# A change to a kernel

A Trainium2 kernel in raw Bass. Each change is traced through the code before it is run; then its result is given, and at the end why.

## The inputs

From the reference program:

~~~python
D_MODEL = 1024
BATCH = 1
SEQ = 1024
DEPTH = 1
D_MIX = D_MODEL
SB_HEAD_DIM = 64
D_SB = D_MIX // 2
SB_HEADS = D_SB // SB_HEAD_DIM
BLOCK_Q = 128
D_LRU = D_MIX // 4
LRU_BLOCKS = 4
LRU_BLOCK = D_LRU // LRU_BLOCKS
LRU_CONV_WIDTH = 4
LRU_C = 8.0
D_CONF = D_MIX // 4
CONF_CONV_WIDTH = 31
D_IN = 3 * D_SB + 2 * D_LRU + 2 * D_CONF
N_GROUPS = 4
EXPERTS_PER_GROUP = 8
N_EXPERTS = N_GROUPS * EXPERTS_PER_GROUP
TOP_K_FINE = 2
D_EXPERT = D_MODEL // 2
MOE_BLOCK = 256
EPS = 1e-6
DEPTH_2 = 2
GRID_W = 64
CTX_LEN = 256
DEEPNORM_ALPHA = (2 * DEPTH_2) ** 0.25
DEEPNORM_BETA = (8 * DEPTH_2) ** -0.25
LN_EPS = 1e-6
N_EVEN = (DEPTH_2 + 1) // 2
N_ODD = DEPTH_2 // 2
GLA_HEADS = 4
GLA_DK = 64
GLA_DV = 128
GLA_QK_W = GLA_HEADS * GLA_DK
GLA_V_W = GLA_HEADS * GLA_DV
GLA_GATE_RANK = 16
GLA_TAU = 16.0
GLA_CHUNK = 64
MLA_HEADS = 8
MLA_NOPE = 64
MLA_ROPE = 32
MLA_V = 64
MLA_Q_RANK = 256
MLA_KV_RANK = 128
MLA_V_W = MLA_HEADS * MLA_V
MLA_SCALE = (MLA_NOPE + MLA_ROPE) ** -0.5
def setup_inputs(seed=0):
    out = dict(first_inputs(seed))
    for name, value in second_inputs(seed + 1).items():
        if name != "x":
            out[name + "_2"] = value
    return out
def setup_inputs(seed=0):
    import zlib
    import numpy as np
    out = dict(_drawn_inputs(seed))
    spreads = {}
    factors = {'k_norm_g': 2.785,
     'lru_ba': 8.0,
     'lru_bx': 6.201,
     'conf_ln_b': 4.255,
     'conf_pw_b': 2.903,
     'ctx_2': 8.0,
     'c_ctx_2': 4.153,
     'ada_b_2': 5.148,
     'gla_b_2': 8.0,
     'gla_norm_g_2': 8.0,
     'mla_q_norm_g_2': 8.0,
     'mla_w_uq_2': 6.905,
     'mla_kv_norm_g_2': 8.0,
     'sgu_b_2': 4.841}
    for name, (base, spread) in spreads.items():
        noise = np.random.default_rng([zlib.crc32(name.encode()), seed]).standard_normal(out[name].shape)
        drawn = base * np.exp(spread * noise) if base else spread * noise
        out[name] = jnp.asarray(drawn.astype(out[name].dtype))
    for name, factor in factors.items():
        out[name] = (out[name] * factor).astype(out[name].dtype)
    return out
~~~

## The kernel

This version passes the check below. Parts that the changes do not touch are left out, as marked.

~~~python
from contextlib import ExitStack
import concourse.bass as bass
from concourse import mybir
F32 = mybir.dt.float32
F32R = mybir.dt.float32r
I32 = mybir.dt.int32
U32 = mybir.dt.uint32
ALU = mybir.AluOpType
ACT = mybir.ActivationFunctionType
AX = mybir.AxisListType.X
ADD, SUB, MUL, MAX, MIN = ALU.add, ALU.subtract, ALU.mult, ALU.max, ALU.min
EPS = 1e-6
# ... lines 13 to 16 left out
    def up(self, *key):
        self.n += self.step
        assert not Signal.settled or self.count[key] == self.n, (self.sem, key)
        self.count[key] = self.n
        return self.sem, self.step
    def at(self, *key):
        return self.sem, self.count[key] if Signal.settled else self.count.get(key, 0)
# ... lines 24 to 26 left out
    def up(self, *key):
        return self.base.up(self.stage, *key)
    def at(self, *key):
        return self.base.at(self.stage, *key)
# ... lines 31 to 39 left out
class On:
    def __init__(self, e):
        self.e, self.had = e, {}
    def wait_ge(self, sem, value):
        if value > self.had.get(id(sem), 0):
            self.had[id(sem)] = value
            self.e.wait_ge(sem, value)
    def then(self, ins, sig, *key):
        ins.then_inc(*sig.up(*key))
        self.wait_ge(*sig.at(*key))
class Ring:
    def __init__(self, banks):
        self.banks, self.bank, self.before, self.empty = banks, {}, {}, {}
        self.start()
    def start(self):
        self.at, self.held = {}, {}
    def take(self, key, order):
        n = self.at.get(order, 0)
        self.at[order] = n + 1
        return self.take_bank(key, order[n % len(order)])
    def take_bank(self, key, b):
        self.bank[key] = b
        self.before[key] = self.held.get(b)
# ... lines 63 to 74 left out
NT = 8
# ... lines 76 to 86 left out
def constants():
# ... lines 88 to 91 left out
    parts = {
# ... lines 93 to 124 left out
def build(nc, A, out):
    constants_at = {}
    at = 0
# ... lines 128 to 132 left out
    NC = at
    ctx = ExitStack()
    with ctx:
        MEM = ctx.enter_context(nc.sbuf_tensor("mem", [128, 401 * K4 // 2], F32))
        mem_at = nc.sbuf_base - 401 * K4 * 2
        CS = ctx.enter_context(nc.sbuf_tensor("cst", [128, NC - 256], F32))
# ... lines 139 to 143 left out
        def sig(name, step=1):
            sigs.append(Signal(ctx.enter_context(nc.semaphore(name)), step))
            return sigs[-1]
        def load(name):
            return sig(name, 16)
# ... lines 149 to 165 left out
        def cst(name):
            o, n = constants_at[name]
            return CS[:, o:o + n]
# ... lines 169 to 180 left out
        ALL = (0, 1, 2, 3, 4, 5, 6, 7)
        def take(p, *key, order=ALL):
            ps = PB.take(key, order)
            for count in PB.emptied(*key):
                p.wait_ge(*count)
            return ps
# ... lines 187 to 205 left out
        class Pieces:
# ... lines 207 to 216 left out
            def rows(self, kb, srcs, R, n):
                w = R // 2 * n
                hi, lo = [], []
                for q in range(2):
                    h, l = self.halves(kb, w, q)
                    for r in range(R // 2):
                        hi.append(h[:, r * n:r * n + n])
                        lo.append(l[:, r * n:r * n + n])
                return Two(hi, lo)
# ... lines 226 to 232 left out
            def fetch(self, p, i, *first, found=None):
# ... lines 234 to 238 left out
                for j, (src, o, m) in enumerate(srcs):
                    p.e.dma_start(mem(self.raw(i), [R, n])[:, :, o:o + m], found if src is None else src
                                  ).then_inc(*self.loads[kb].up(self.name, i, j))
            def raw(self, i):
                kb, _, R, n = self.pieces[i]
# ... lines 244 to 246 left out
            def landed(self, i):
                kb, srcs, _, _ = self.pieces[i]
                return self.loads[kb].at(self.name, i, len(srcs) - 1)
            def split_scalar(self, p, i):
                kb, _, R, n = self.pieces[i]
                w = R // 2 * n
                p.wait_ge(*self.landed(i))
                for q in range(2):
                    h, _ = self.halves(kb, w, q)
                    p.e.activation(h, mem(self.raw(i), [R * n])[:, w * q:w * q + w], ACT.Copy).then_inc(*self.hi_done.up(i, q))
            def split_vector(self, p, i):
                kb, _, R, n = self.pieces[i]
                w = R // 2 * n
                p.wait_ge(*self.landed(i))
                for q in range(2):
                    h, l = self.halves(kb, w, q)
                    p.wait_ge(*self.hi_done.at(i, q))
                    p.e.tensor_tensor(l, mem(self.raw(i), [R * n])[:, w * q:w * q + w], h.bitcast(F32), SUB
                                      ).then_inc(*self.lo_done.up(i, q))
# ... lines 266 to 290 left out
        class Turned:
# ... lines 292 to 300 left out
            def part(self, q):
                if isinstance(q, tuple):
                    return q
                return range(self.n) if q is None else range(self.g * q, min(self.g * q + self.g, self.n))
# ... lines 305 to 310 left out
            def stats_vector(self, p, arrived, q=None):
                for i in self.part(q):
                    for count in arrived(i):
                        p.wait_ge(*count)
                    bn_row(p, self.dve, i, self.get(i))
                self.mean_square_vector(p, q)
            def mean_square_vector(self, p, q=None):
                a, b = self.part(q)[0], self.part(q)[-1] + 1
# ... lines 319 to 322 left out
            def stats_scalar(self, p, q=None):
                a, b = self.part(q)[0], self.part(q)[-1] + 1
                if not self.center:
                    p.wait_ge(*self.dve.at("ms", q))
                    src = sq8[:, a:b]
                else:
                    p.wait_ge(*self.dve.at("mv", b - 1))
                    src = mvv[:, a:b, 1]
                rsqrt(p, rs8[:, a:b], src, 1, self.act, "rs", q).then_inc(*self.act.up("rs", q))
            def center_vector(self, p, q=None):
                a, b = self.part(q)[0], self.part(q)[-1] + 1
                p.wait_ge(*self.act.at("rs", q))
                p.e.scalar_tensor_tensor(nb8[:, a:b], mvv[:, a:b, 0], -1.0, rs8[:, a:b], MUL, MUL).then_inc(*self.dve.up("nb", q))
            def norm_vector(self, p, q=None):
                if self.center:
                    p.wait_ge(*self.dve.at("nb", q))
                p.wait_ge(*self.act.at("rs", q))
                for i in [i for i in self.part(q) if i % 2]:
                    self.place_free(p, i)
                    if self.center:
                        o = p.e.tensor_scalar(self.tmp[i], self.get(i), rs8[:, i:i + 1], nb8[:, i:i + 1], MUL, ADD)
                    else:
                        o = p.e.tensor_scalar(self.tmp[i], self.get(i), rs8[:, i:i + 1], None, MUL)
                    o.then_inc(*self.dve.up("norm", i))
            def norm_scalar(self, p, q=None):
                if self.center:
                    p.wait_ge(*self.dve.at("nb", q))
                p.wait_ge(*self.act.at("rs", q))
                for i in [i for i in self.part(q) if i % 2 == 0]:
                    self.place_free(p, i)
                    if self.center:
                        o = p.e.activation(self.tmp[i], self.get(i), ACT.Identity, scale=rs8[:, i:i + 1], bias=nb8[:, i:i + 1])
                    else:
                        o = p.e.activation(self.tmp[i], self.get(i), ACT.Copy, scale=rs8[:, i:i + 1])
                    o.then_inc(*self.act.up("norm", i))
            def blocks(self, half=None, cs=range(8)):
                return [(q, c, min(self.g, self.n - self.g * q)) for q in range((self.n + self.g - 1) // self.g) for c in cs
                        if half in (None, q)]
            def turn_tensor(self, p, half=None, cs=range(8), order=ALL):
                for q, c, m in self.blocks(half, cs):
                    ps = take(p, self.name, q, c, order=order)
                    for j in range(m):
                        i = self.g * q + j
# ... lines 366 to 371 stand in the diff
                    src, h = PB.ps(self.name, q, c)[:, 0:128 * m], self.dst.hi[c][:, s_]
                    p.wait_ge(*self.pe.at(q, c))
# ... lines 374 to 387 left out
            def split_vector(self, p, half=None, cs=range(8)):
                p.wait_ge(*self.dve.at("norm", self.part(half)[-1] // 2 * 2 + 1 if self.n > 1 else 0))
                for q, c, m in self.blocks(half, cs):
                    s_ = slice(128 * self.g * q, 128 * self.g * q + 128 * m)
                    src, h, l = PB.ps(self.name, q, c)[:, 0:128 * m], self.dst.hi[c][:, s_], self.dst.lo[c][:, s_]
                    if self.shift is not None and self.by_vector(q, c):
                        self.mod_vector(p, q, c, m)
                    p.wait_ge(*self.act.at("hi", q, c))
                    if self.shift is None:
                        o = p.e.scalar_tensor_tensor(l, src, self.scale[:, c:c + 1], h.bitcast(F32), MUL, SUB)
                    else:
                        o = p.e.tensor_tensor(l, src, h.bitcast(F32), SUB)
# ... lines 400 to 405 stand in the diff
        rows = mem(150, [256])
        ct = small(94)
# ... lines 408 to 414 left out
        def tap(j, r):
            return ctv[:, j, r:r + 1]
# ... lines 417 to 427 stand in the diff
            p.e.dma_start(rows[0:31, :], A["conf_dw_w"][0]).then_inc(*columns_in.up("dw"))
            for r, nm in enumerate(("conf_dw_b", "conf_ln_g", "conf_ln_b", "conf_pw_b")):
                p.e.dma_start(rows[31 + r:32 + r, :], A[nm]).then_inc(*columns_in.up(nm))
            p.e.dma_start(rows[35:39, :], A["lru_conv_w"][0]).then_inc(*columns_in.up("cw"))
            for r, nm in enumerate(("lru_conv_b", "lru_ba", "lru_bx", "lru_lambda")):
                p.e.dma_start(rows[39 + r:40 + r, :], A[nm]).then_inc(*columns_in.up(nm))
            p.e.dma_start(rows[43:47, :], A["out_norm_g"][0].rearrange("(m n) -> m n", m=4)).then_inc(*columns_in.up("all"))
# ... lines 435 to 441 left out
        def rows_tensor(p):
            p.wait_ge(*columns_in.at("all"))
            ps = take(p, "rows")
            for j in range(2):
                last = p.e.transpose(ps[:, 47 * j:47 * j + 47], rows[0:47, 128 * j:128 * j + 128], cst("ident")[0:47, 0:47])
            last.then_inc(*pro_pe.up("rows"))
        def rows_vector(p):
            p.wait_ge(*pro_pe.at("rows"))
            p.e.tensor_copy(ct, PB.ps("rows")[:, 0:94]).then_inc(*pro_dve.up("ct"))
            PB.frees(("rows",), pro_dve.at("ct"))
        HT2 = two_rows(32, 0, T)
        XIN = [mem(112 + 4 * i, [D]) for i in range(NT)]
        n1 = Turned("norm1", NT, lambda i: XIN[i], False, HT2, g1, None)
# ... lines 455 to 462 stand in the diff
            WI.split_scalar(p, 1)
            n1.stats_scalar(p, 1)
# ... lines 465 to 472 stand in the diff
            n1.stats_vector(p, lambda i: [x_in[i].at("x")], 1)
            WI.split_vector(p, 1)
            n1.norm_vector(p, 1)
        QK = mem(112, [8, T])
        VH = [rounded(TB + 2 * i, 512) for i in range(NT)]
        VL = [rounded(80 + 2 * i, 512) for i in range(NT)]
# ... lines 479 to 489 left out
        in_pe, in_act, in_dve = sig("in_pe"), sig("in_act"), sig("in_dve")
        lru_pe, lru_act, lru_dve = sig("lru_pe"), sig("lru_act"), sig("lru_dve")
        conf_pe, conf_act, conf_dve, pw_in = sig("conf_pe"), sig("conf_act"), sig("conf_dve"), load("pw_in")
# ... lines 493 to 495 left out
        def run(steps, n=1):
            for _ in range(n):
                next(steps, None)
        def project_sync(p):
            for i in range(1, 8):
                WI.fetch(p, i)
# ... lines 502 to 511 stand in the diff
                    first_gate_tensor(p)
                else:
                    p.wait_ge(*n1.half_there(half))
# ... lines 515 to 526 left out
            for k, (e, half) in enumerate(QKT):
# ... lines 528 to 531 left out
                for _ in range(2):
# ... lines 533 to 541 left out
            for i in range(NT):
# ... lines 543 to 549 left out
        def first_gate_tensor(p):
            ps = take(p, "cg", 0, 0)
            for c in range(8):
                p.wait_ge(*n1.dve.at("lo", 0, c))
# ... lines 554 to 560 left out
        def project_scalar(p, lru, conf):
            for k, (j, half) in enumerate(CU):
                if k == 1:
                    n1.split_scalar(p, 1)
# ... lines 565 to 810 left out
        def conf_vector(p):
            p.wait_ge(*pro_pool.at("up"))
            p.wait_ge(*n1.pe.at(1, 7))
# ... lines 814 to 844 left out
        def conf_pool(p):
            p.wait_ge(*pro_pe.at("rows"))
# ... lines 847 to 850 left out
        DV, DVD = mem(96, [NT, 512]), mem(TB, [NT, 512])
# ... lines 852 to 865 left out
        def attention_sync(p):
# ... lines 867 to 879 left out
            for i in range(NT):
                if i == 6:
                    p.wait_ge(*wo_dve.at(1))
                p.e.dma_start(X[:, i, :], xs[:, i, :]).then_inc(*x_in[i].up("again"))
# ... lines 884 to 941 left out
        def weighted_tensor(p, s):
# ... lines 943 to 950 left out
            for kb in range(2 * g + 2):
                parts = [(DV, 0, 256)] if kb < 2 * g else [(DVD, 0, 128), (DV, 128, 128)] if kb == 2 * g else [(DVD, 128, 128)]
# ... lines 953 to 974 left out
        def attention_scalar(p, conf):
# ... lines 976 to 978 left out
            p.e.activation(STEP[:, 383:384], cst("ident")[:, 127:128], ACT.Copy).then_inc(*at_act.up("step"))
# ... lines 980 to 1170 left out
        def w_out_vector(p):
# ... lines 1172 to 1180 left out
            for i in range(NT):
                p.wait_ge(*x_in[i].at("again"))
                for q in range(2):
                    s_ = slice(512 * q, 512 * q + 512)
                    p.wait_ge(*wo_pe.at(i, q))
                    p.e.tensor_tensor(X[:, i, s_], PB.ps("wo", i, q), X[:, i, s_], ADD).then_inc(*wo_dve.up("x", i, q))
# ... lines 1187 to 1276 left out
        def ada_tensor(p, i0, i1):
            for i in range(i0, i1):
                g, k = 1 + i // 4, i % 4
                ps = take_bank(p, 4 + g, "ada", g) if k == 0 else PB.ps("ada", g)
                if k == 0:
                    p.wait_ge(*ada_act.at("silu"))
                    ada_bias(p, ps, g, 1)
                p.wait_ge(*ada_slot(i).at("ada", i, 1))
                for h in range(2):
                    for j in range(4):
                        last = mm(p, ps[32 * j:32 * j + 32, 0:384], SCPS[1][:, 2 * k + h, :],
                                  mem(ADA_AT[i][h], [1536])[:, 384 * j:384 * j + 384], False, k == 3 and h == 1)
                last.then_inc(*ada_pe.up(i))
# ... lines 1290 to 1376 left out
        def rows_turned_tensor(p, q, order):
            for c in range(8):
                ps = take(p, "h2", q, c, order=order)
                for j in range(4):
                    p.wait_ge(*n2_dve.at("h", 4 * q + j))
                    last = p.e.transpose(ps[:, 128 * j:128 * j + 128], H2[4 * q + j][:, c::8], cst("ident"))
# ... lines 1383 to 1392 left out
        def norm2_tensor(p):
# ... lines 1394 to 1396 left out
            for i in range(NT):
                q, h, j = i // 4, i % 4 // 2, i // 4 * 2 + i % 2
                p.wait_ge(*n2_act.at("logits", q))
                ps = PB.ps("tokens", h) if j else take(p, "tokens", h, order=FEW)
# ... lines 1401 to 1407 stand in the diff
            for s in shape:
                n *= s
# ... lines 1410 to 1419 left out
        rt_pe, rt_act, rt_dve = sig("rt_pe"), sig("rt_act"), sig("rt_dve")
        L = tmp(8, 36)
# ... lines 1422 to 1424 left out
        x4, x1, x2 = tmp(8), tmp(8), tmp(8)
        mc, ec, oc, sc, wg_ = tmp(8), tmp(8, 4), tmp(8, 4), tmp(8), tmp(8)
        mask, pen, LM = tmp(8, 32), tmp(8, 32), tmp(8, 32)
        m1, m2, o1, o2 = tmp(8), tmp(8), tmp(8, 32), tmp(8, 32)
        G1, G2 = small(8), small(8)
        e2, s2 = tmp(8), tmp(8)
        OO, PR, TOT = whole_numbers(8, 32), whole_numbers(8, 32), whole_numbers(32)
        BELOW, EVERY = rounded(59, 256)[:, 0:128], rounded(59, 256)[:, 128:256]
        NV, NVI, CN, ON, BO = tmp(32), tmp(32), tmp(32), tmp(32), tmp(32)
        PO, OV, PS_ = tmp(8, 32), tmp(8, 32), tmp(8, 2)
        EB, EF = tmp(15, 32), tmp(16)
        EI = small(16).bitcast(I32)
        EVEN = NBLK + NBLK % 2
        RANK, KEY, SPARE, CAPS = tmp(32), tmp(32), tmp(32), tmp(32)
        RIVAL = mem(60, [32, 32])
        ORDER = small(32 - HEADS).bitcast(I32)
        SLOT, BLK, RH, SL = tmp(16), tmp(16), rounded(56, 16 * EVEN).rearrange("p (a b) -> p a b", a=16), \
            rounded(34.5, 2048).rearrange("p (a b) -> p a b", a=16)
        ROW, TOK = tmp(NBLK), tmp(NBLK)
# ... lines 1444 to 1448 left out
            p.then(p.e.tensor_tensor(o, o, iota, ADD), rt_dve, "at", *key)
# ... lines 1450 to 1455 left out
        def router_vector(p):
# ... lines 1457 to 1522 left out
            for i in range(4):
                s_ = slice(4 * i, 4 * i + 4)
                e.tensor_tensor(SL[:, s_, :], cst("iota").unsqueeze(1).broadcast_to([128, 4, 128]),
                                SLOT[:, s_].unsqueeze(2).broadcast_to([128, 4, 128]), ALU.is_equal).then_inc(*rt_dve.up("in slot", i))
# ... lines 1527 to 1544 left out
        def order_vector(p):
            e = p.e
            p.then(e.tensor_tensor(RIVAL, KEY.unsqueeze(1).broadcast_to([128, 32, 32]),
                                   cst("iota")[:, 0:32].unsqueeze(2).broadcast_to([128, 32, 32]), ALU.is_equal), rt_dve, "whose place")
            p.then(e.tensor_tensor(RIVAL, RIVAL, cst("iota")[:, 0:32].unsqueeze(1).broadcast_to([128, 32, 32]), MUL), rt_dve, "expert there")
# ... lines 1550 to 1556 stand in the diff
            p.then(p.e.scalar_tensor_tensor(ROW, ps, -1.0, ROW, ADD, ADD), rt_dve, "row")
            PB.frees(("tab",), rt_dve.at("row"))
# ... lines 1559 to 1565 stand in the diff
            p.e.activation(ec, ec, ACT.Exp).then_inc(*rt_act.up("ec"))
            p.wait_ge(*rt_dve.at("d2"))
# ... lines 1568 to 1619 left out
        WE = Pieces("experts", pieces, slot_in)
# ... lines 1621 to 1629 left out
        rows_in = [load("rows0_in"), load("rows1_in")]
# ... lines 1631 to 1634 left out
        def experts_sync(p):
            first = {0: [ada_pe.at(9), h2_rest_out.at(7), n2_pe.at("t", 1, 7)], 1: [ada_pe.at(10)], 2: [ada_pe.at(11)], 3: [ada_pe.at(8)], 4: [n2_pe.at("logits", 1)], 5: [n2_pe.at("logits", 1), ada_out.at(3)], 6: [ada_pe.at(7)]}
            whose = {r: r for r in range(HEADS)}
            for i in range(len(pieces)):
# ... lines 1639 to 1648 left out
                if i == len(pieces) // 2:
                    p.wait_ge(*rt_dve.at("rows"))
# ... lines 1651 to 1653 left out
        def gather(p, n):
# ... lines 1655 to 1658 left out
            p.e.indirect_dma_start(out=XGB[k], out_offset=None, in_=h2d,
                                   in_offset=bass.IndirectOffsetOnAxis(ap=TAB[:, BLOCK_AT[n]:BLOCK_AT[n] + 1].bitcast(U32), axis=0),
                                   bounds_check=T - 1, oob_is_err=False).then_inc(*rows_in[k].up(n))
        def scatter(p, n):
            k = n % 2
            p.wait_ge(*rt_dve.at("rows"))
# ... lines 1665 to 1695 left out
        def turn_tensor(p, n):
            k = n % 2
            p.wait_ge(*rows_in[k].at(n))
            for q in range(2):
                ps = take_bank(p, q, "x", n, q)
                for c in range(4):
                    last = p.e.transpose(ps[:, 128 * c:128 * c + 128], XGB[k][:, 4 * q + c::8], cst("ident"))
                last.then_inc(*moe_pe.up("x", n, q))
# ... lines 1704 to 1709 left out
        def block_products(p, n, ps, x, xf, mine, c, s_, first, end):
# ... lines 1711 to 1713 left out
            for m, i in enumerate(mine):
                r = slice(64 * m, 64 * m + 64)
                _, _, R, w = pieces[i]
# ... lines 1717 to 1818 left out
        def down_scalar(p, n):
# ... lines 1820 to 1822 left out
            for o in range(2):
                p.wait_ge(*moe_pe.at("y", n, 1, o))
                p.e.activation(YBE[k][:, 512 * o:512 * o + 512], PB.ps("y", n, o), ACT.Copy).then_inc(*moe_act.up("y", n, o))
# ... lines 1826 to 1832 stand in the diff
                    context_stats_vector(p)
                product_vector(p, e, 1, (lambda: turn_vector(p, e + 1)) if e + 1 < NMB else None)
# ... lines 1835 to 1850 left out
        def product_vector(p, n, v, middle):
# ... lines 1852 to 1855 left out
            if v == 1:
# ... lines 1857 to 1866 left out
                if n == NMB - 1:
                    nC.norm_vector(p)
# ... lines 1869 to 1877 left out
        ov_pe, ov_act, ov_dve, ov_pool = sig("ov_pe"), sig("ov_act"), sig("ov_dve"), sig("ov_pool")
        ov_rows = [load("ov_rows0_in"), load("ov_rows1_in")]
        ov_w = [load("ov_gate_in"), load("ov_up_in"), load("ov_down_in")]
        ov_y = [load("ov_y0_out"), load("ov_y1_out")]
        OVW = [mem(72, [8, 512]), mem(126, [8, 512]), mem(88, [4, 1024])]
        XGO = [mem(188, [1024]), mem(142, [1024])]
        def overflow(p, name, body):
            p.wait_ge(*rt_dve.at("ei"))
            blocks = p.e.value_load(EI[0:1, 15:16], min_val=0, max_val=15)
# ... lines 1887 to 1998 left out
        def combine_sync(p):
            for i in range(NT + 3):
# ... lines 2001 to 2004 left out
                if i >= 3:
                    p.e.dma_start(x2d[i - 3], XC[i - 3]).then_inc(*x_in[i - 3].up("kept"))
# ... lines 2007 to 2019 left out
        def kept(p):
            for i in range(NT):
                p.wait_ge(*x_in[i].at("kept"))
# ... lines 2023 to 2062 left out
        def even_sync(p):
            combine_sync(p)
            WV.fetch(p, 2)
            for i in range(2):
                p.wait_ge(*x_in[i].at("kept"))
# ... lines 2068 to 2176 left out
        def values_by_chunks(p, tiles_, w, nrm, group, order, then=None):
# ... lines 2178 to 2788 left out
        def up_sync(p):
# ... lines 2790 to 2809 left out
            for i in range(NT):
                p.wait_ge(*x_in[i].at("kept"))
                p.e.dma_start(X[:, i, :], x2d[i]).then_inc(*x_in[i].up("x2"))
# ... lines 2813 to 3090 left out
        HI_Y = {60: 0, 61: 1, 62: 2, 63: 3, 64: 4, 65: 5, 67: 6}
        HI_W = {69: 0, 71: 1}
# ... lines 3093 to 3179 left out
        def latent_pool(p):
            up_done(p)
            for t, (hp, half, i) in enumerate(STEPS[:-1]):
                if i % 5:
# ... lines 3184 to 3188 left out
                    if i % 5 == 1:
                        if g == 15:
                            p.wait_ge(*ml_dve.at("y", 2, 1))
                        elif g >= 2:
# ... lines 3193 to 3195 left out
                        p.wait_ge(*ml_pool.at(t - 1))
                        a = sums
# ... lines 3198 to 3209 stand in the diff
                for q in order:
                    a, b = self.loads[q]
                    p.e.dma_start(self.W[:, a:b, :], self.wv[:, a:b, :]).then_inc(*self.w_in[q].up())
            def weights_there(self, p, j):
                for (a, b), arrived in zip(self.loads, self.w_in):
                    if a <= j < b:
                        p.wait_ge(*arrived.at())
            def rows_sync(self, p):
                l = self.layer
                ada_written(p)
                p.e.dma_start(self.G, ada_d[l, 0:1, 2048:3072].broadcast_to([128, 1024])).then_inc(*self.rows_in[0].up())
                p.e.dma_start(self.P1, A["post_ln_g_2"][l:l + 1, :].broadcast_to([128, 1024])).then_inc(*self.rows_in[1].up())
                p.e.dma_start(self.P2, A["post_ln_b_2"][l:l + 1, :].broadcast_to([128, 1024])).then_inc(*self.rows_in[2].up())
            def hi_y(self, p, j):
                p.e.activation(self.parts[0].hi[j], self.tile(j), ACT.Copy).then_inc(*self.act.up("y", j))
            def hi_w(self, p, j):
                self.weights_there(p, j)
                p.e.activation(self.parts[1].hi[j], self.W[:, j, :], ACT.Copy).then_inc(*self.act.up("w", j))
            def lo_y(self, p, j):
                y, _ = self.parts
                p.wait_ge(*self.act.at("y", j))
                p.e.tensor_tensor(y.lo[j], self.tile(j), y.hi[j].bitcast(F32), SUB).then_inc(*self.dve.up("y", j))
            def lo_w(self, p, j):
                _, w = self.parts
# ... lines 3234 to 3236 left out
            def split_scalar(self, p):
                self.before(p)
                for j in range(8):
                    if j not in self.made[0]:
                        self.hi_y(p, j)
                for j in range(8):
                    if j not in self.made[1]:
                        self.hi_w(p, j)
            def split_vector(self, p):
                self.before(p)
                for j in range(8):
                    if j not in self.made[0]:
                        self.lo_y(p, j)
                for j in range(8):
                    if j not in self.made[1]:
                        self.lo_w(p, j)
            def tensor3(self, p, order=(tuple(range(8)),), lead=0, end=NT, banks=ALL):
                y, w = self.parts
                both = sum(order, ())
                for tiles_, groups in ((range(lead), order), (range(lead, end), (both,))):
                    for i, n, js in [(i, 0, groups[0]) for i in tiles_] + [(i, 1, groups[1]) for i in tiles_ if len(groups) == 2]:
                        for q in range(2):
                            ps = PB.ps("post", self.layer, i, q) if n else take(p, "post", self.layer, i, q, order=banks)
# ... lines 3260 to 3266 left out
            def rounds3(self, p, tiles_, groups, banks, amid):
                y, w = self.parts
                for n, js in enumerate(groups):
                    for k, i in enumerate(tiles_):
                        for q in range(2):
                            ps = PB.ps("post", self.layer, i, q) if n else take_bank(p, banks[2 * k + q], "post", self.layer, i, q)
# ... lines 3273 to 3280 left out
            def scalar(self, p, beside=lambda i: None):
                for i in range(NT):
# ... lines 3283 to 3286 left out
                    for s_ in self.columns(i):
                        p.e.activation(self.x(i)[:, s_], self.x(i)[:, s_], ACT.Identity, scale=rs8[:, i:i + 1], bias=nb8[:, i:i + 1]
                                       ).then_inc(*self.act.up("x", i, s_.start))
                    beside(i)
            def columns(self, i):
                return [slice(0, 512), slice(512, 1024)] if i == NT - 1 else [slice(0, 1024)]
# ... lines 3293 to 3299 stand in the diff
                        p.wait_ge(*self.pe.at(i, q))
                        if i:
                            p.wait_ge(*self.dve.at("x", i - 1, q))
                        p.then(p.e.tensor_tensor(self.tmps[q], PB.ps("post", self.layer, i, q), self.G[:, s_], MUL), self.dve, "t", i, q)
                        PB.frees(("post", self.layer, i, q), self.dve.at("t", i, q))
                        p.e.scalar_tensor_tensor(self.x(i)[:, s_], self.x(i)[:, s_], float(4 ** 0.25), self.tmps[q], MUL, ADD
                                                 ).then_inc(*self.dve.up("x", i, q))
                    p.wait_ge(*self.dve.at("x", i, 1))
                    bn_row(p, self.dve, i, self.x(i))
# ... lines 3309 to 3315 stand in the diff
                    x = self.x(i)[:, s_]
# ... lines 3317 to 3335 stand in the diff
        def latent_done(p):
            p.wait_ge(*ml_dve.at("y", 3, 1))
            p.wait_ge(*ml_pe.at("pv", 79))
            p.wait_ge(*ml_pe.at("sum", 79))
            gla_done(p)
        post0 = Post("post0", 0, "even_w_out_2", mem(48, [8, 1024]), (112, 116, 122), [mem(163, [512]), mem(165, [512])],
# ... lines 3342 to 3348 stand in the diff
        FE, FO = mem(112, [4, 512]), mem(120, [4, 512])
        FA = [mem(186 + 2 * j, [511]) for j in range(2)]
# ... lines 3351 to 3354 left out
        x3d = nc.dram_tensor("x3d", [NT, 128, D], F32).ap()
        dft = [A["k_dft"][part].rearrange("(t p) k -> p t k", p=128) for part in range(2)]
        WD = Pieces("odd_w", wide(OS[0], OS[1], w_d, 1536) +
                    [piece(OS[(i + 2) % 3], w_d, c) for i, c in enumerate((0, 256, 1024, 1280, 2048, 2304, 512, 768))] +
                    [(OS[(part + 10) % 3], [(dft[part], 0, 256)], 4, 256) for part in range(2)], slot_in)
# ... lines 3360 to 3363 left out
        nO = Turned("odd_norm", NT, lambda i: X[:, i, :], True, HO, SCL["l1"], SH["l1"],
                    at=(184, 188, 192, 196, 128, 132, 136, 140), by_scalar=[(0, c) for c in (1, 3, 5, 7)])
        AHEAD, LATE, TURN, VALUE = (0, 1, 2, 3), (4, 5, 6, 7), (4, 5), (0, 1, 2, 3, 6, 7)
        dfc_in, sgub_in, sgw_in = load("dfc_in"), load("sgub_in"), load("sgw_in")
        od_pe, od_act, od_dve = [Later(x, "odd") for x in (ml_pe, ml_act, ml_dve)]
        JH = [(j, half) for j in range(2) for half in range(2)]
        CHANNELS = [("f", 0), ("f", 2), ("u", 0), ("u", 2), ("gate", 0), ("gate", 2), ("fg", 0), ("fg", 2)]
        def half_of(t):
            return slice(512 * t, 512 * t + 512)
        def odd_sync(p):
            for i in range(NT):
                if i == 6:
                    p.wait_ge(*post0.pe.at("first round"))
                    for k in range(2):
                        WD.fetch(p, k)
                post0.row_done(p, i)
                p.e.dma_start(x3d[i], X[:, i, :]).then_inc(*x_in[i].up("kept again"))
            p.wait_ge(*nO.pe.at(0, 7))
            p.e.dma_start(DFC, A["k_small"][:, NC - 256:NC]).then_inc(*dfc_in.up())
# ... lines 3383 to 3387 left out
            post1.weights_sync(p, (1, 0))
            p.wait_ge(*od_pe.at("dft", 3, 1))
            for i in range(NT):
                p.wait_ge(*x_in[i].at("kept again"))
                p.e.dma_start(post1.x(i), x3d[i]).then_inc(*x_in[i].up("x3"))
                if i == 0:
                    post1.rows_sync(p)
        def odd_tensor(p):
            w = joined(WD.two[0], WD.two[1])
            for half in range(2):
                for c in range(8):
# ... lines 3399 to 3407 left out
                    if half + ahead // 8 < 2 and (half or c not in (4, 5)):
                        nO.turn_tensor(p, half + ahead // 8, range(ahead % 8, ahead % 8 + 1), order=TURN)
            ps = take(p, "sgw", order=TURN)
            p.wait_ge(*sgw_in.at())
            for g_ in range(4):
                last = p.e.transpose(ps[:, 128 * g_:128 * g_ + 128], SGW[:, g_, :], cst("ident"))
# ... lines 3414 to 3425 left out
            for i in range(4):
                for part, F in enumerate((FE, FO)):
                    ps = take(p, "ab", i, part)
                    for g_ in range(4):
                        c_ = slice(128 * g_, 128 * g_ + 128)
                        last = mm(p, ps[:, c_], F[:, g_, 128 * i:128 * i + 128], DFC[:, 128 * part:128 * part + 128], True, True)
                    last.then_inc(*od_pe.up("ab", i, part))
# ... lines 3433 to 3435 left out
            for g_ in range(4):
                for part in range(2):
                    ps = take(p, "dft", g_, part)
                    p.wait_ge(*WD.lo_done.at(10 + part, 1))
                    for i in range(4):
                        n, s_ = 2 * i + part, slice(256 * (i // 2), 256 * (i // 2) + 256)
                        last = mm3(p, ps[:, s_], Two([AB.hi[n]], [AB.lo[n]]), Two([WD.two[10 + part].hi[i]], [WD.two[10 + part].lo[i]]), 0,
                                   slice(128 * g_, 128 * g_ + 128), slice(0, 256), i % 2 == 0, i % 2 == 1)
                    last.then_inc(*od_pe.up("dft", g_, part))
# ... lines 3445 to 3456 left out
        def odd_scalar(p):
# ... lines 3458 to 3474 left out
            for n, (name, j0) in enumerate(CHANNELS):
# ... lines 3476 to 3492 left out
                if n == 6:
                    for g_ in range(4):
                        p.wait_ge(*od_dve.at("ys", 2 * g_ + 1))
                        p.wait_ge(*od_pe.at("sv", 3, 1))
                        post1.hi_y(p, 4 + g_)
            p.wait_ge(*od_pe.at("fg", 3, 1))
            for i in range(4):
                for part in range(2):
                    p.wait_ge(*od_pe.at("ab", i, part))
                    p.e.activation(AB.hi[2 * i + part], PB.ps("ab", i, part), ACT.Copy).then_inc(*od_act.up("ab", i, part))
            p.wait_ge(*od_pe.at("k512"))
            for j in (4, 5, 6, 7, 0, 1, 2, 3):
                post1.hi_w(p, j)
            p.e.preload_act_table_set(LN_EXP)
            for g_ in range(4):
# ... lines 3508 to 3510 left out
                post1.hi_y(p, g_)
        def beside_post0_scalar(p):
            def beside(i):
                if i == 4:
                    nO.stats_scalar(p, 0)
                    nO.norm_scalar(p, 0)
                elif i == 5:
                    nO.split_scalar(p, 0, range(2))
                    WD.split_scalar(p, 0)
                    nO.split_scalar(p, 0, range(2, 4))
                    WD.split_scalar(p, 1)
                    nO.stats_scalar(p, (4, 5))
                elif i == 6:
                    p.wait_ge(*post0.pe.at(7, 1))
                    nO.norm_scalar(p, (4, 5))
                    nO.split_scalar(p, 0, range(4, 6))
            return beside
        def beside_post0_vector(p):
            def beside(i):
                if i in (1, 2, 3, 4, 5):
                    odd_row_vector(p, i - 1)
                if i == 4:
                    nO.center_vector(p, 0)
                    nO.norm_vector(p, 0)
                elif i == 5:
                    odd_lo_vector(p, 0, 2)
                    odd_row_vector(p, 5)
                    WD.split_vector(p, 0)
                elif i == 6:
                    odd_lo_vector(p, 2, 4)
                    WD.split_vector(p, 1)
                    p.wait_ge(*post0.pe.at(7, 1))
                    nO.center_vector(p, (4, 5))
                    nO.norm_vector(p, (4, 5))
                    odd_lo_vector(p, 4, 5)
            return beside
        def odd_row_vector(p, i):
            post0.row_done(p, i)
            bn_row(p, nO.dve, i, X[:, i, :])
        def odd_lo_vector(p, c0, c1):
            for c in range(c0, c1):
                p.wait_ge(*x_in[c].at("kept again"))
                p.wait_ge(*(nO.dve if c % 2 else nO.act).at("norm", c))
                nO.split_vector(p, 0, range(c, c + 1))
        def odd_vector(p):
            odd_lo_vector(p, 5, 6)
            odd_row_vector(p, 6)
            post0.last_rows(p)
            nO.center_vector(p, (6,))
            odd_row_vector(p, 7)
            odd_lo_vector(p, 6, 7)
            nO.center_vector(p, (7,))
            nO.norm_vector(p, (7,))
            odd_lo_vector(p, 7, 8)
            nO.split_vector(p, 1)
            p.wait_ge(*nO.pe.at(1, 7))
            p.then(p.e.memset(FO[:, :, 0:1], 0.0), od_dve, "fo0")
            WD.split_vector(p, 2)
# ... lines 3569 to 3616 left out
            for i in range(4):
                for part in range(2):
                    p.wait_ge(*od_act.at("ab", i, part))
                    p.e.tensor_tensor(AB.lo[2 * i + part], PB.ps("ab", i, part), AB.hi[2 * i + part].bitcast(F32), SUB
                                      ).then_inc(*od_dve.up("ab", i, part))
# ... lines 3622 to 3660 left out
        def out_of_dft(p, g_):
# ... lines 3662 to 3674 left out
            for part in range(2):
                PB.frees(("dft", g_, part), od_dve.at("plus", g_))
# ... lines 3677 to 3681 left out
        post1 = Post("post1", 1, "odd_w_out_2", mem(0, [8, 1024]), (40, 44, 48), [mem(36, [512]), mem(38, [512])],
                     lambda j: FT[:, j, :] if j < 4 else UT[:, j - 4, :], lambda i: x_in[i].at("x3"), odd_done,
# ... lines 3684 to 3687 left out
        out_done = load("out_done")
        def out_sync(p):
            for i in range(NT):
                for s_ in post1.columns(i):
                    p.wait_ge(*post1.done(i, s_))
                    p.e.dma_start(od[:, i, s_], post1.x(i)[:, s_]).then_inc(*out_done.up(i, s_.start))
# ... lines 3694 to 3700 left out
        def sync(e):
# ... lines 3702 to 3712 left out
            post0.rows_sync(p)
            odd_sync(p)
# ... lines 3715 to 3729 stand in the diff
            even_tensor(p, latents_tensor(p))
            gla_tensor(p)
            up_tensor(p)
            latent_tensor(p)
            post0.tensor3(p, end=6, banks=AHEAD)
            post0.rounds3(p, (6, 7), ((4, 5, 6, 7), (0, 1, 2, 3)), LATE, lambda p: nO.turn_tensor(p, 0, range(4), order=AHEAD))
            odd_tensor(p)
            post1.tensor3(p, ((4, 5, 6, 7), (0, 1, 2, 3)), 3)
        def scalar(e):
# ... lines 3739 to 3754 left out
            post0.split_scalar(p)
            post0.scalar(p, beside_post0_scalar(p))
            odd_scalar(p)
            post1.scalar(p)
        def vector(e):
# ... lines 3760 to 3776 left out
            post0.split_vector(p)
            post0.vector(p, beside_post0_vector(p))
            odd_vector(p)
            post1.vector(p)
        def gpsimd(e):
# ... lines 3782 to 3787 left out
            overflow(p, "gpsimd", overflow_pool)
            moves_pool(p, (6, 7))
# ... lines 3790 to 3797 stand in the diff
        Signal.settled = True
        for s in sigs:
# ... lines 3800 to 3823 left out
~~~

## The check

Each version is built for the chip and then run in the instruction-level simulator with its race detector on. The run must end, and the outputs must be finite and agree with the reference within bounds. A version can fail by a data race, a semaphore race, a deadlock, NaN or inf, wrong values, a read of memory that it has not written, or a refusal by the build. The simulator fills memory that was never written with NaN and refuses most reads of bytes that still belong to an earlier tile. The race detector takes semaphore waits and drains, with what follows from them, as order. Queue order serves between TensorE's matmuls and transposes, except in the row-tile case below; on another engine it does not order a compute instruction's write after an earlier compute instruction's read, whatever the distance. It also counts as data races, when nothing orders them, two engines on one PSUM bank and 32-partition quadrant, reads included; two matmuls from different row tiles of one tiling mode into one bank and quadrant; and two Pool instructions in which different Q7 cores both read or both write the same 16 partitions, the cores being counted from each operand's start partition. A wait on an engine's compute instruction covers its earlier compute instructions. Most reads of SBUF or PSUM bytes last written under another tensor's name are refused, padding included.

## Change 1, to the kernel above

~~~diff
--- before.py
+++ after.py
@@ -366,6 +366,16 @@
                         p.wait_ge(*(self.dve if i % 2 else self.act).at("norm", i))
                         last = p.e.transpose(ps[:, 128 * j:128 * j + 128], self.tmp[i][:, c::8], cst("ident"))
                     last.then_inc(*self.pe.up(q, c))
+            def turn_rows_tensor(self, p, half, order=ALL):
+                blocks = self.blocks(half)
+                banks_ = [take(p, self.name, q, c, order=order) for q, c, _ in blocks]
+                for i in self.part(half):
+                    p.wait_ge(*(self.dve if i % 2 else self.act).at("norm", i))
+                    for (q, c, _), ps in zip(blocks, banks_):
+                        j = i - self.g * q
+                        last = p.e.transpose(ps[:, 128 * j:128 * j + 128], self.tmp[i][:, c::8], cst("ident"))
+                        if i == self.part(half)[-1]:
+                            last.then_inc(*self.pe.up(q, c))
             def split_scalar(self, p, half=None, cs=range(8)):
                 for q, c, m in self.blocks(half, cs):
                     s_ = slice(128 * self.g * q, 128 * self.g * q + 128 * m)
@@ -400,6 +410,7 @@
                     o.then_inc(*self.dve.up("lo", q, c))
                     PB.frees((self.name, q, c), self.dve.at("lo", q, c))
         consts_in, columns_in, gates_in, g1_in = load("consts_in"), load("columns_in"), load("gates_in"), load("g1_in")
+        ident_in = load("ident_in")
         x_in = [load(f"x{i}_in") for i in range(NT)]
         pro_pe, pro_act, pro_dve, pro_pool = sig("pro_pe"), sig("pro_act"), sig("pro_dve"), sig("pro_pool")
         g1, gq, gk = small(8), small(1), small(1)
@@ -417,11 +428,14 @@
         def prologue_sync(p):
             for i in range(NT):
                 p.e.dma_start(XIN[i], xs[:, i, :]).then_inc(*x_in[i].up("x"))
-                if i == 3:
-                    p.e.dma_start(CS[:, :], A["k_small"][:, 0:NC - 256]).then_inc(*consts_in.up())
+                if i == 0:
+                    p.e.dma_start(CS[:, 0:128], A["k_small"][:, 0:128]).then_inc(*ident_in.up())
+                elif i == 3:
                     WI.fetch(p, 0)
+            p.e.dma_start(CS[:, 128:NC - 256], A["k_small"][:, 128:NC - 256]).then_inc(*consts_in.up())
         def prologue_pool(p):
             p.e.dma_start(g1, A["norm1_g"][0].rearrange("(p c) -> p c", c=8)).then_inc(*g1_in.up())
+            p.wait_ge(*x_in[3].at("x"))
             for g, nm in ((gq, "q_norm_g"), (gk, "k_norm_g")):
                 for h in range(2):
                     p.e.dma_start(g[64 * h:64 * h + 64, :], A[nm][0].rearrange("(p c) -> p c", c=1)).then_inc(*columns_in.up(nm, h))
@@ -455,8 +469,9 @@
         def norm1_scalar(p):
             p.e.preload_act_table_set(LN_EXP)
             p.wait_ge(*pro_dve.at("eps"))
-            n1.stats_scalar(p, 0)
-            n1.norm_scalar(p, 0)
+            for i in range(4):
+                n1.stats_scalar(p, (i,))
+                n1.norm_scalar(p, (i,))
             WI.split_scalar(p, 0)
             p.wait_ge(*g1_in.at())
             n1.split_scalar(p, 0)
@@ -465,8 +480,10 @@
             n1.norm_scalar(p, 1)
         def norm1_vector(p):
             p.e.memset(epsc, EPS).then_inc(*pro_dve.up("eps"))
-            n1.stats_vector(p, lambda i: [x_in[i].at("x")], 0)
-            n1.norm_vector(p, 0)
+            for i in range(4):
+                n1.stats_vector(p, lambda i: [x_in[i].at("x")], (i,))
+                if i >= 2:
+                    n1.norm_vector(p, (2 * i - 3,))
             WI.split_vector(p, 0)
             p.wait_ge(*g1_in.at())
             n1.split_vector(p, 0)
@@ -502,10 +519,11 @@
             WI.fetch(p, 8, lru_dve.at("y", 1), lru_pe.at("g", 1, 1, 1))
             WI.fetch(p, 9)
         def project_tensor(p, lru, conf):
-            n1.turn_tensor(p, 0)
+            n1.turn_rows_tensor(p, 0)
             for k, (j, half) in enumerate(CU):
                 if k == 1:
                     n1.turn_tensor(p, 1)
+                    p.wait_ge(*consts_in.at())
                     rows_tensor(p)
                 p.wait_ge(*WI.lo_done.at(j, 1))
                 if k == 0:
@@ -1401,7 +1419,7 @@
                 last = p.e.transpose(ps[:, 36 * j:36 * j + 36], LT[64 * h:64 * h + 36, 128 * j:128 * j + 128],
                                      cst("ident")[64 * h:64 * h + 36, 64 * h:64 * h + 36])
             last.then_inc(*n2_pe.up("tokens"))
-            ada_tensor(p, 0, 9)
+            ada_tensor(p, 0, 5)
         rt_at = [34.5]
         def tmp(*shape):
             n = 1
@@ -1550,7 +1568,6 @@
             p.then(e.tensor_reduce(SPARE, RIVAL, AX, ADD), rt_dve, "order")
             e.tensor_copy(ORDER, SPARE[:, HEADS:32]).then_inc(*rt_dve.up("experts in order"))
         def table_vector(p):
-            WE.split_vector(p, 0)
             p.wait_ge(*rt_pe.at("tab"))
             ps = PB.ps("tab")[:, 0:NBLK]
             p.then(p.e.tensor_scalar(ROW, ps, 0.0, 8192.0, ALU.is_equal, MUL), rt_dve, "none")
@@ -1559,7 +1576,8 @@
             whole(p, TOK, ROW, 2, "token")
             p.e.tensor_copy(TAB, TOK).then_inc(*rt_dve.up("tab"))
             p.e.tensor_copy(TROW, ROW).then_inc(*rt_dve.up("rows"))
-            for i in range(1, 3):
+            order_vector(p)
+            for i in range(3):
                 WE.split_vector(p, i)
         def router_scalar(p):
             p.wait_ge(*rt_dve.at("ec"))
@@ -1826,7 +1844,6 @@
                 PB.frees(("y", n, o), moe_act.at("y", n, o))
         def experts_vector(p):
             turn_vector(p, 0)
-            order_vector(p)
             product_vector(p, 0, 0, None)
             for e in range(NMB):
                 if e == NMB - 6:
@@ -3198,12 +3215,12 @@
                     p.e.tensor_tensor(sums, a, PT[t % 4], ADD).then_inc(*ml_pool.up(t))
         class Post:
             def __init__(self, name, layer, w_dram, W, at, tmps, tile, arrived, before, parts, x=lambda i: X[:, i, :],
-                         loads=((0, 4), (4, 8)), made=((), ()), shared=False):
-                self.parts, self.x, self.loads, self.made, self.shared = parts, x, loads, made, shared
+                         loads=((0, 4), (4, 8)), made=((), ())):
+                self.parts, self.x, self.loads, self.made = parts, x, loads, made
                 self.layer, self.W, self.tmps, self.tile, self.arrived, self.before = layer, W, tmps, tile, arrived, before
                 self.wv = A[w_dram][0].rearrange("(j p) n -> p j n", p=128)
                 self.G, self.P1, self.P2 = [mem(kb, [1024]) for kb in at]
-                self.pe, self.act, self.dve, self.pool = sig(name + "_pe"), sig(name + "_act"), sig(name + "_dve"), sig(name + "_pool")
+                self.pe, self.act, self.dve = sig(name + "_pe"), sig(name + "_act"), sig(name + "_dve")
                 self.w_in = [load(name + f"_w{n}_in") for n in range(len(loads))]
                 self.rows_in = [load(name + "_gate_in"), load(name + "_ln_g_in"), load(name + "_ln_b_in")]
             def weights_sync(self, p, order=(0, 1)):
@@ -3293,7 +3310,11 @@
             def vector(self, p, beside=lambda i: None):
                 self.before(p)
                 p.wait_ge(*self.rows_in[0].at())
+                for q in range(1, 3):
+                    p.wait_ge(*self.rows_in[q].at())
                 for i in range(NT):
+                    if i:
+                        self.rows(p, self.dve, i - 1)
                     p.wait_ge(*self.arrived(i))
                     for q in range(2):
                         s_ = slice(512 * q, 512 * q + 512)
@@ -3309,7 +3330,7 @@
                     p.wait_ge(*self.act.at("r", i))
                     p.e.scalar_tensor_tensor(nb8[:, i:i + 1], mvv[:, i, 0:1], -1.0, rs8[:, i:i + 1], MUL, MUL).then_inc(*self.dve.up("nb", i))
                     beside(i)
-                if not self.shared:
+                if self.layer:
                     self.last_rows(p)
             def rows(self, p, s, i, columns=None):
                 for s_ in columns or self.columns(i):
@@ -3317,19 +3338,10 @@
                     p.wait_ge(*self.act.at("x", i, s_.start))
                     p.then(p.e.tensor_tensor(x, x, self.P1[:, s_], MUL), s, "g", i, s_.start)
                     p.e.tensor_tensor(x, x, self.P2[:, s_], ADD).then_inc(*s.up("rows", i, s_.start))
-            def pool_rows(self, p):
-                for q in range(1, 3):
-                    p.wait_ge(*self.rows_in[q].at())
-                for i in range(NT - 1):
-                    self.rows(p, self.pool, i)
-                if self.shared:
-                    self.rows(p, self.pool, NT - 1, self.columns(NT - 1)[:1])
             def last_rows(self, p):
-                for q in range(1, 3):
-                    p.wait_ge(*self.rows_in[q].at())
-                self.rows(p, self.dve, NT - 1, self.columns(NT - 1)[self.shared:])
+                self.rows(p, self.dve, NT - 1)
             def done(self, i, s_):
-                return (self.pool if i < NT - 1 or self.shared and s_.start == 0 else self.dve).at("rows", i, s_.start)
+                return self.dve.at("rows", i, s_.start)
             def row_done(self, p, i):
                 for s_ in self.columns(i):
                     p.wait_ge(*self.done(i, s_))
@@ -3342,7 +3354,7 @@
                      lambda j: YG[:, j, :] if j < 4 else YM[:, j - 4, :], lambda i: x_in[i].at("x2"), latent_done,
                      (Two([rounded(80 + 4 * j, 1024) for j in range(8)], [rounded(147 + 4 * j if j < 4 else 16 + 4 * j, 1024) for j in range(8)]),
                       Two([rounded(kb, 1024) for kb in (176, 180, 126, 130, 134, 138, 167, 171)], [rounded(48 + 4 * j, 1024) for j in range(8)])),
-                     loads=((0, 4), (4, 6), (6, 8)), made=(tuple(HI_Y.values()), tuple(HI_W.values())), shared=True)
+                     loads=((0, 4), (4, 6), (6, 8)), made=(tuple(HI_Y.values()), tuple(HI_W.values())))
         OS = (64, 96, 80)
         FGT, UT, VT = mem(128, [4, 1024]), mem(144, [4, 1024]), mem(160, [8, 512])
         FT = FGT
@@ -3715,15 +3727,16 @@
             out_sync(p)
         def tensor(e):
             p = On(e)
-            p.wait_ge(*consts_in.at())
+            p.wait_ge(*ident_in.at())
             conf = conf_tensor(p)
             project_tensor(p, lru_tensor(p), conf)
             attention_tensor(p, conf)
             w_out_tensor(p)
             norm2_tensor(p)
             router_tensor(p)
-            ada_tensor(p, 9, 12)
+            ada_tensor(p, 5, 10)
             table_tensor(p)
+            ada_tensor(p, 10, 12)
             experts_tensor(p)
             context_tensor(p)
             overflow(p, "tensor", overflow_tensor)
@@ -3790,8 +3803,6 @@
             gla_pool(p)
             up_pool_copies(p)
             latent_pool(p)
-            post0.pool_rows(p)
-            post1.pool_rows(p)
         Signal.settled = False
         for engine in (tensor, scalar, vector, gpsimd, sync):
             engine(Still())
~~~

### Trace

1. Hunks in order.
 - Hunk 1 adds `turn_rows_tensor`: eight PSUM banks taken together, then transposes row tile by row tile, signal `self.pe`.
 - Hunk 2 adds load semaphore `ident_in`.
 - Hunk 3 splits the `CS` load into columns 0:128 and 128:NC-256, moves the second part last, and gives Pool a wait on `x_in[3]`.
 - Hunks 4 and 5 make norm1's first half run per tile, with keys `(i,)`.
 - Hunk 6 calls the new turn and adds a `consts_in` wait before `rows_tensor`.
 - Hunk 7 cuts `ada_tensor(p, 0, 9)` to 0..5.
 - Hunks 8, 9 and 10 reorder `table_vector` and move `order_vector` into it; it leaves `experts_vector`.
 - Hunks 11 to 14 drop `shared` and the Pool signal in `Post`, and put `rows` on the Vector engine, one iteration late.
 - Hunk 15 drops `shared=True` from post0.
 - Hunk 16 makes tensor wait on `ident_in`, with ada split 5..10, table, 10..12.
 - Hunk 17 removes both `pool_rows` calls.

2. `turn_rows_tensor(p, 0)`. `blocks(0)` gives (0, c, 4) for c = 0..7. Eight `take` calls on `ALL` give banks 0..7, the same sequence as the old turn. Could the eighth take wait on a bank this same call holds? The order has eight distinct banks, so it does not wrap. Tile i = 0 writes columns 0:128 of every bank, and i = 3 writes 384:512 and increments `self.pe.up(0, c)` in c order. Split reads wait on `self.pe.at(q, c)`. A transpose needs no accumulation, so clearing bits in the bank is harmless. Closed.

3. norm1 per tile. Vector trips: i=0 statistics (0,); i=1 statistics (1,); i=2 statistics (2,), then `norm_vector(p, (1,))`; i=3 statistics (3,), then `(3,)`. Scalar trips: `stats_scalar((i,))` waits on `ms` of (i,), then `norm_scalar((i,))` acts only for i = 0 and 2. Does the Vector norm of tile 1 wait on something Vector has not reached? It needs `rs` (1,), which needs `ms` (0,) and (1,), both issued before trip 2. If the norm is in place, its write follows the earlier statistics read through `ms`, then `rs`. `split_vector` waits on `norm` 3, which is signalled. Closed; the inside of `mean_square_vector` is left out.

4. Constants. `cst("ident")` must lie in columns 0:128; the layout lines are left out. The other `CS` columns come under `consts_in`, and tensor waits on it before `rows_tensor`. `ct` readers therefore follow it through `pro_pe` "rows". The Pool wait on `x_in[3].at("x")` asks for 16, from the first load of that semaphore; sync issues that without waiting on Pool. Closed as far as printed.

5. ada. Group 1 is i = 0..3 in bank 5, group 2 is 4..7 in bank 6, group 3 is 8..11 in bank 7. After the change, group 2 is open across `router_tensor` and group 3 across `table_tensor`. Whether those take bank 6 or 7, and where the Scalar engine evacuates group 2 relative to `router_scalar`, stands in lines left out. Open, not used for the verdict.

6. `table_vector` now waits on `tab` first. PE issues table before ada 10 and 11, and piece 2's fetch waits on `ada_pe.at(11)`. `WE.split_vector(p, 2)` comes after the table work on Vector, and PE's ada 10 and 11 need no such split by any printed line. No cycle shows. `RIVAL` at 60 KiB is written earlier; its earlier occupants are left out.

7. `Post.vector`, on a single engine now. Trip i begins with `if i: self.rows(p, self.dve, i - 1)`, so the increments `rows` are made as follows: row 0 in trip 1, row 4 in trip 5, row 5 in trip 6, row 6 in trip 7. Row 7 comes from `last_rows`. `beside(i)` runs at the end of trip i. `rows(i-1)` waits on `self.act.at("x", i - 1, ...)`, which Scalar signals after `nb` i-1 from the previous trip; that part closes.

8. What does `beside` ask of those rows? For i in 1..5 it calls `odd_row_vector(p, i - 1)`. That calls `post0.row_done(p, i - 1)`, hence `self.done`, now `self.dve.at("rows", i - 1, 0)`. Trip 1 asks for row 0, made at the start of trip 1. Trip 4 asks for row 3, made at the start of trip 4. Trip 5 asks for row 4, also made.

9. Trip 5 has more: `elif i == 5:` runs `odd_lo_vector(p, 0, 2)` and then `odd_row_vector(p, 5)`. That waits on `post0.dve.at("rows", 5, 0)`. The increment is made by `self.rows(p, self.dve, 5)`, which the same Vector stream issues at the start of trip 6. Could the wait be skipped by `On.had`? Only if a value at least as high had been waited for. `up` raises n monotonically in issue order, and row 5's count is above every Vector count issued through trip 5, so the wait is emitted.

10. Could another engine reach that count? `self.dve` increments all come from Vector's own instructions, and `pool_rows`, which formerly let Pool make row 5 meanwhile, is gone. The diff has no hunk on `beside_post0_vector`, `odd_row_vector` or `row_done`'s body. Vector therefore waits for its own future instruction. The settled assertion does not catch it, since both passes issue the same order and produce the same counts.

11. Remaining places. `odd_vector` asks for row 6, made in trip 7, then calls `last_rows`, then row 7: fine in itself. Post1 has `self.layer` 1, so `last_rows` runs inside `vector`, with a do-nothing `beside`: fine. The early waits on `rows_in[1]` and `rows_in[2]` are met by `rows_sync`, which depends on `ada_written`.

12. Weighing. The ada and `RIVAL` moves hang on unseen lines and are only possible faults, though they would be met earlier. The Vector self-wait in post0's trip 5 is certain on every schedule: PE, Scalar and sync then stall behind row 5. The forecast is a hang there.

Verdict before the run: it deadlocks (chance of passing: 3 in 100).

### Result

The version deadlocked.

~~~text
DeadlockException: Deadlock detected!
simulate(): machine quiescent with 20 timeline(s) still parked — deadlock:
  core 0 I-14054: parked on SemWait { wait: SyncWait { sync_type: semaphore, id: 100, ant_name: Some("slot64_in"), wait_mode: sem_ge_imm, wait_value: Some(656), wait_reg: None }, receive_overhead_ns: 8 }
  core 0 I-17452: parked on SemWait { wait: SyncWait { sync_type: semaphore, id: 231, ant_name: Some("post0_dve"), wait_mode: sem_ge_imm, wait_value: Some(70), wait_reg: None }, receive_overhead_ns: 7 }
[cut]
~~~

## Trying a fix

Steps 9 and 10 found it: `post0_dve` 70 is likely row 5's `rows`. `slot64_in` 656 likely waits for `WD.fetch`, which sync issues after `row_done(5)`. Row 5 must therefore be made inside trip 5, before `odd_row_vector(p, 5)`; postponing only its statistics keeps the cycle. The message is cut.

~~~diff
--- before.py
+++ after.py
@@ -3314,5 +3314,5 @@
                     p.wait_ge(*self.rows_in[q].at())
                 for i in range(NT):
-                    if i:
+                    if i and (self.layer or i != 6):
                         self.rows(p, self.dve, i - 1)
                     p.wait_ge(*self.arrived(i))
@@ -3547,4 +3547,5 @@
                 elif i == 5:
                     odd_lo_vector(p, 0, 2)
+                    post0.rows(p, post0.dve, 5)
                     odd_row_vector(p, 5)
                     WD.split_vector(p, 0)
~~~

Row 5 needs Scalar's `x` 5, issued before Scalar's `beside(5)`, so it can be made in trip 5. Sync then passes row 5 and fetches `WD` before either engine's split needs it. The guard keeps post0 from applying the row twice; post1 keeps its order. Rows 6 and 7 are made before they are asked for. The risk is a fault hidden behind the hang, such as a race or the unseen bank choices of the moved ada work. Chance of passing: 77 in 100.

The patched version passed the check.

The run confirms that making row 5 in trip 5, with its guard, ends the hang and brings no fault that the check sees; nothing was run on a chip. It cures the fault and keeps the move to Vector, but row 5 loses its one-trip delay. "Row 5 must therefore be made inside trip 5" is too strong: by the printed lines, the fetch could go before `row_done(5)`, with both engines' row-5 statistics in trip 6. Reading `post0_dve` 70 as row 5 and `slot64_in` 656 as `WD.fetch` rests on left-out lines; the self-wait, and the order of `WD.fetch` behind `row_done(5)`, are in printed ones.

## Why change 1 failed

The deciding rule comes from the code: one engine's stream cannot pass a wait for its own later increment. Before the change `pool_rows` made row 5 on Pool while Vector waited in trip 5. A chip would hang too; the Trainium skill's page on debugging hangs lists unsatisfiable waits as a cause.

The trace in hindsight. The forecast was right. Step 9 decided it, with step 10 naming the lost Pool stream. Steps 8 to 11 leave out the second cycle through `WD.fetch` at `if i == 6:` and `WD.split_vector(p, 0)`; step 12 has sync and Scalar only stalling behind row 5, although removing the self-wait alone would still hang. The doubts in steps 5 and 6 (ada banks, `RIVAL`) rested on left-out lines; the patched version keeps those edits unchanged, and the check finds no fault in them. Step 4's layout of `ident` and step 3's inside of `mean_square_vector` were also unseen, and the patched version keeps those edits too.

To carry over. When work moves from a helper engine into another engine's stream, check each wait of that stream for the moved work, callbacks included, against the place that now makes the increment, and follow other queues, such as a DMA fetch placed behind the same rows, for a second cycle.
